# Reordering the scalar-engine exponentials and narrowing the waits in the mLSTM step loop of the hybrid diffusion step

A Trainium2 kernel in raw Bass, reviewed for correctness before it was run.

## The reference

~~~python
import jax, jax.numpy as jnp
from jax import lax
import numpy as np
D_MODEL = 1024
BATCH = 1
SEQ = 128
DEPTH = 2
DEC_BATCH = 1
DEC_SEQ = 512
PAST_LEN = 128
GRID_W = 64
ML_HEADS = 4
ML_HEAD_DIM = 128
ML_WIDTH = ML_HEADS * ML_HEAD_DIM
ML_CHUNK = 64
CV_WIDTH = 512
CV_TAPS = 3
NA_HEADS = 8
NA_HEAD_DIM = 64
NA_WIDTH = NA_HEADS * NA_HEAD_DIM
NA_WIN_ROWS = 8
NA_WIN_COLS = 16
NA_QBLOCK = 16
NA_KBAND = 32
N_BRANCH = 3
N_EXPERTS = 16
EC_CAPACITY_FACTOR = 2
MOE_FF = 1024
ROPE_BASE = 10000.0
NORM_EPS = 1e-6
PROJ_SIZES = (ML_WIDTH, ML_WIDTH, ML_WIDTH, ML_WIDTH, 2 * ML_HEADS, 2 * ML_HEADS,
              CV_WIDTH, CV_WIDTH, CV_WIDTH, NA_WIDTH, NA_WIDTH, NA_WIDTH, N_BRANCH * D_MODEL)
PROJ_WIDTH = sum(PROJ_SIZES)
kernel_name = 'hybrid_mlstm_conv_natten_ec_diffusion_step'
def rmsnorm(x, g):
    xf = x.astype(jnp.float32)
    y = xf * lax.rsqrt(jnp.mean(xf * xf, axis=-1, keepdims=True) + NORM_EPS)
    return (y * g.astype(jnp.float32)).astype(x.dtype)
def head_rms(x, g):
    return rmsnorm(x, g)
def modulation(cvec, w, b):
    m = jax.nn.silu(cvec) @ w + b
    return jnp.split(m, 6, axis=-1)
def rope_1d(x, pos):
    half = x.shape[-1] // 2
    freqs = ROPE_BASE ** (-jnp.arange(half, dtype=jnp.float32) / half)
    ang = pos[:, None] * freqs[None, :]
    cos = jnp.cos(ang)[None, :, None, :]
    sin = jnp.sin(ang)[None, :, None, :]
    x1, x2 = x[..., :half], x[..., half:]
    return jnp.concatenate([x1 * cos - x2 * sin, x1 * sin + x2 * cos], axis=-1).astype(x.dtype)
def rope_2d(x):
    t = jnp.arange(x.shape[1])
    row = (t // GRID_W).astype(jnp.float32)
    col = (t % GRID_W).astype(jnp.float32)
    half = x.shape[-1] // 2
    return jnp.concatenate([rope_1d(x[..., :half], row), rope_1d(x[..., half:], col)], axis=-1)
def mlstm_chunk_scan(q, k, v, ig, lf, c0, n0, m0):
    bsz, n_tok, n_h, d = q.shape
    n_chunk = n_tok // ML_CHUNK
    def chunks4(a):
        return a.reshape(bsz, n_chunk, ML_CHUNK, n_h, a.shape[-1]).transpose(1, 0, 3, 2, 4)
    def chunks3(a):
        return a.reshape(bsz, n_chunk, ML_CHUNK, n_h).transpose(1, 0, 3, 2)
    lower = jnp.tril(jnp.ones((ML_CHUNK, ML_CHUNK), dtype=bool))
    def step(carry, xs):
        c_prev, n_prev, m_prev = carry
        qc, kc, vc, ic, fc = xs
        b = jnp.cumsum(fc, axis=-1)
        dlog = jnp.where(lower, b[..., :, None] - b[..., None, :] + ic[..., None, :], -jnp.inf)
        m_t = jnp.maximum(b + m_prev[..., None], jnp.max(dlog, axis=-1))
        inter = jnp.exp(b + m_prev[..., None] - m_t)
        s = jnp.einsum('bhtd,bhsd->bhts', qc, kc) * jnp.exp(dlog - m_t[..., None])
        num = inter[..., None] * jnp.einsum('bhtd,bhdv->bhtv', qc, c_prev) + jnp.einsum('bhts,bhsv->bhtv', s, vc)
        den = inter * jnp.einsum('bhtd,bhd->bht', qc, n_prev) + jnp.sum(s, axis=-1)
        h = num / jnp.maximum(jnp.abs(den), jnp.exp(-m_t))[..., None]
        m_new = m_t[..., -1]
        w_end = jnp.exp(b[..., -1:] - b + ic - m_new[..., None])
        decay = jnp.exp(b[..., -1] + m_prev - m_new)
        c_new = decay[..., None, None] * c_prev + jnp.einsum('bhs,bhsd,bhsv->bhdv', w_end, kc, vc)
        n_new = decay[..., None] * n_prev + jnp.einsum('bhs,bhsd->bhd', w_end, kc)
        return (c_new, n_new, m_new), h
    (c_f, n_f, m_f), hs = lax.scan(step, (c0, n0, m0),
                                   (chunks4(q), chunks4(k), chunks4(v), chunks3(ig), chunks3(lf)))
    h = hs.transpose(1, 0, 3, 2, 4).reshape(bsz, n_tok, n_h, d)
    return h, c_f, n_f, m_f
def mlstm_bidir(q, k, v, ig, lf, c0, n0, m0):
    rev = lambda a: jnp.flip(a, axis=1)
    h_f, cf, nf, mf = mlstm_chunk_scan(q, k, v, ig[:, :, 0], lf[:, :, 0], c0[:, 0], n0[:, 0], m0[:, 0])
    h_b, cb, nb, mb = mlstm_chunk_scan(rev(q), rev(k), rev(v), rev(ig[:, :, 1]), rev(lf[:, :, 1]),
                                       c0[:, 1], n0[:, 1], m0[:, 1])
    return (h_f + rev(h_b), jnp.stack([cf, cb], axis=1), jnp.stack([nf, nb], axis=1),
            jnp.stack([mf, mb], axis=1))
def short_conv(x, w):
    pad = CV_TAPS // 2
    xp = jnp.pad(x, ((0, 0), (pad, pad), (0, 0)))
    n = x.shape[1]
    return sum(xp[:, j:j + n] * w[j] for j in range(CV_TAPS))
def na_context(q, k, v):
    s = jnp.einsum('bqhd,bkhd->bhqk', q, k, preferred_element_type=jnp.float32) * NA_HEAD_DIM ** -0.5
    p = jax.nn.softmax(s, axis=-1)
    return jnp.einsum('bhqk,bkhd->bqhd', p.astype(v.dtype), v)
def na_latent(q, k, v, ck, cv, rpb):
    bsz, n_tok, n_h, dh = q.shape
    rows = n_tok // GRID_W
    kh = min(NA_WIN_ROWS, rows)
    ncb = GRID_W // NA_QBLOCK
    scale = NA_HEAD_DIM ** -0.5
    qb = q.reshape(bsz, rows, ncb, NA_QBLOCK, n_h, dh)
    kg = k.reshape(bsz, rows, GRID_W, n_h, dh)
    vg = v.reshape(bsz, rows, GRID_W, n_h, dh)
    r = jnp.arange(rows)
    row_idx = jnp.clip(r - NA_WIN_ROWS // 2, 0, rows - kh)[:, None] + jnp.arange(kh)[None, :]
    col_start = jnp.clip(jnp.arange(GRID_W) - NA_WIN_COLS // 2, 0, GRID_W - NA_WIN_COLS)
    band_start = jnp.clip(col_start[::NA_QBLOCK], 0, GRID_W - NA_KBAND)
    band_idx = band_start[:, None] + jnp.arange(NA_KBAND)[None, :]
    ri = row_idx[:, :, None, None]
    bi = band_idx[None, None]
    k_blk = kg[:, ri, bi]
    v_blk = vg[:, ri, bi]
    sw = jnp.einsum('brnqhd,brinjhd->bhrnqij', qb, k_blk, preferred_element_type=jnp.float32) * scale
    qcol = jnp.arange(ncb)[:, None] * NA_QBLOCK + jnp.arange(NA_QBLOCK)[None, :]
    qs = col_start[qcol]
    kcol = band_idx[:, None, :]
    valid = (kcol >= qs[..., None]) & (kcol < qs[..., None] + NA_WIN_COLS)
    dr = row_idx - r[:, None] + NA_WIN_ROWS - 1
    dc = jnp.clip(kcol - qcol[..., None] + NA_WIN_COLS - 1, 0, 2 * NA_WIN_COLS - 2)
    bias = rpb[:, dr[:, None, None, :, None], dc[None, :, :, None, :]]
    sw = jnp.where(valid[:, :, None, :], sw + bias[None].astype(jnp.float32), -jnp.inf)
    sc = jnp.einsum('brnqhd,bmhd->bhrnqm', qb, ck, preferred_element_type=jnp.float32) * scale
    n_win = kh * NA_KBAND
    joint = jnp.concatenate([sw.reshape(sw.shape[:5] + (n_win,)), sc], axis=-1)
    p = jax.nn.softmax(joint, axis=-1).astype(v.dtype)
    pw = p[..., :n_win].reshape(sw.shape)
    pc = p[..., n_win:]
    out = (jnp.einsum('bhrnqij,brinjhd->brnqhd', pw, v_blk)
           + jnp.einsum('bhrnqm,bmhd->brnqhd', pc, cv))
    return out.reshape(bsz, n_tok, n_h, dh)
def token_mixer(h, ml_state, na_ctx, w_in, b_in, ml_fbias, ml_out_g, cv_w, na_q_g, na_k_g,
                w_pa, w_pb, w_pc, w_o):
    latent = na_ctx is not None
    bsz, n_tok, _ = h.shape
    f32 = jnp.float32
    p = h @ w_in + b_in
    (mq, mk, mv, mo, mi, mf, cb, cc, ch, nq, nk, nv, gt) = jnp.split(
        p, np.cumsum(PROJ_SIZES)[:-1].tolist(), axis=-1)
    ml_heads = lambda a: a.reshape(bsz, n_tok, ML_HEADS, ML_HEAD_DIM).astype(f32)
    mq, mk, mv = ml_heads(mq), ml_heads(mk), ml_heads(mv)
    if latent:
        mq, mk = rope_2d(mq), rope_2d(mk)
    mk = mk * ML_HEAD_DIM ** -0.5
    ig = mi.reshape(bsz, n_tok, 2, ML_HEADS).astype(f32)
    lf = jax.nn.log_sigmoid(mf.reshape(bsz, n_tok, 2, ML_HEADS).astype(f32) + ml_fbias.astype(f32))
    h_ml, c_s, n_s, m_s = mlstm_bidir(mq, mk, mv, ig, lf, ml_state[0], ml_state[1], ml_state[2])
    y_ml = head_rms(h_ml, ml_out_g.reshape(ML_HEADS, ML_HEAD_DIM)).reshape(
        bsz, n_tok, ML_WIDTH).astype(h.dtype) * jax.nn.sigmoid(mo)
    y_cv = cb * short_conv(cc * ch, cv_w)
    na_heads = lambda a: a.reshape(bsz, n_tok, NA_HEADS, NA_HEAD_DIM)
    nq = head_rms(na_heads(nq), na_q_g)
    nk = head_rms(na_heads(nk), na_k_g)
    nv = na_heads(nv)
    if latent:
        y_na = na_latent(nq, nk, nv, na_ctx[0], na_ctx[1], na_ctx[2])
    else:
        y_na = na_context(nq, nk, nv)
    y_na = y_na.reshape(bsz, n_tok, NA_WIDTH)
    g = jax.nn.sigmoid(gt.reshape(bsz, n_tok, N_BRANCH, D_MODEL))
    merged = g[:, :, 0] * (y_ml @ w_pa) + g[:, :, 1] * (y_cv @ w_pb) + g[:, :, 2] * (y_na @ w_pc)
    return merged @ w_o, (c_s, n_s, m_s), nk, nv
def expert_choice_ffn(h, w_router, w_gate, w_up, w_down):
    bsz, n_tok, d = h.shape
    cap = EC_CAPACITY_FACTOR * n_tok // N_EXPERTS
    aff = jax.nn.softmax((h @ w_router).astype(jnp.float32), axis=-1)
    gate, idx = lax.top_k(jnp.swapaxes(aff, 1, 2), cap)
    xg = jax.vmap(lambda hb, ib: hb[ib])(h, idx)
    a = jnp.einsum('becd,edf->becf', xg, w_gate)
    u = jnp.einsum('becd,edf->becf', xg, w_up)
    y = jnp.einsum('becf,efd->becd', jax.nn.silu(a) * u, w_down) * gate[..., None].astype(h.dtype)
    return jax.vmap(lambda yb, ib: jnp.zeros((n_tok, d), h.dtype).at[ib.reshape(-1)].add(
        yb.reshape(-1, d)))(y, idx)
def setup_inputs(seed: int = 0) -> dict:
    key = jax.random.key(seed)
    ks = jax.random.split(key, 32)
    def nrm(i, shape, s=1.0):
        return jax.random.normal(ks[i], shape, jnp.float32) * s
    return {
        'x_prompt': nrm(0, (BATCH, SEQ, D_MODEL)),
        'x_sample': nrm(1, (DEC_BATCH, DEC_SEQ, D_MODEL)),
        'c': nrm(2, (DEC_BATCH, D_MODEL)),
        'cache_ctx_k': nrm(3, (DEC_BATCH, DEPTH, PAST_LEN, NA_HEADS, NA_HEAD_DIM)),
        'cache_ctx_v': nrm(4, (DEC_BATCH, DEPTH, PAST_LEN, NA_HEADS, NA_HEAD_DIM)),
        'state_mlstm_c': nrm(5, (DEC_BATCH, DEPTH, 2, ML_HEADS, ML_HEAD_DIM, ML_HEAD_DIM), 0.3),
        'state_mlstm_n': nrm(6, (DEC_BATCH, DEPTH, 2, ML_HEADS, ML_HEAD_DIM), 0.3),
        'state_mlstm_m': jax.random.uniform(ks[7], (DEC_BATCH, DEPTH, 2, ML_HEADS), jnp.float32, 0.0, 3.0),
        'c_ctx': nrm(8, (D_MODEL,)),
        'ada_w': nrm(9, (DEPTH, D_MODEL, 6 * D_MODEL), 0.3 * D_MODEL ** -0.5),
        'ada_b': nrm(10, (DEPTH, 6 * D_MODEL), 0.02),
        'norm1_g': 1.0 + nrm(11, (DEPTH, D_MODEL), 0.02),
        'norm2_g': 1.0 + nrm(12, (DEPTH, D_MODEL), 0.02),
        'w_in': nrm(13, (DEPTH, D_MODEL, PROJ_WIDTH), D_MODEL ** -0.5),
        'b_in': nrm(14, (DEPTH, PROJ_WIDTH), 0.02),
        'ml_fbias': 3.0 + nrm(15, (DEPTH, 2, ML_HEADS), 0.5),
        'ml_out_g': 1.0 + nrm(16, (DEPTH, ML_WIDTH), 0.02),
        'cv_w': nrm(17, (DEPTH, CV_TAPS, CV_WIDTH), CV_TAPS ** -0.5),
        'na_q_g': 1.0 + nrm(18, (DEPTH, NA_HEAD_DIM), 0.02),
        'na_k_g': 1.0 + nrm(19, (DEPTH, NA_HEAD_DIM), 0.02),
        'na_rpb': nrm(20, (DEPTH, NA_HEADS, 2 * NA_WIN_ROWS - 1, 2 * NA_WIN_COLS - 1), 0.02),
        'w_pa': nrm(21, (DEPTH, ML_WIDTH, D_MODEL), ML_WIDTH ** -0.5),
        'w_pb': nrm(22, (DEPTH, CV_WIDTH, D_MODEL), CV_WIDTH ** -0.5),
        'w_pc': nrm(23, (DEPTH, NA_WIDTH, D_MODEL), NA_WIDTH ** -0.5),
        'w_o': nrm(24, (DEPTH, D_MODEL, D_MODEL), D_MODEL ** -0.5),
        'w_router': nrm(25, (DEPTH, D_MODEL, N_EXPERTS), D_MODEL ** -0.5),
        'w_gate': nrm(26, (DEPTH, N_EXPERTS, D_MODEL, MOE_FF), D_MODEL ** -0.5),
        'w_up': nrm(27, (DEPTH, N_EXPERTS, D_MODEL, MOE_FF), D_MODEL ** -0.5),
        'w_down': nrm(28, (DEPTH, N_EXPERTS, MOE_FF, D_MODEL), MOE_FF ** -0.5),
    }
def reference(x_prompt, x_sample, c, cache_ctx_k, cache_ctx_v, state_mlstm_c, state_mlstm_n,
              state_mlstm_m, c_ctx, ada_w, ada_b, norm1_g, norm2_g, w_in, b_in, ml_fbias, ml_out_g,
              cv_w, na_q_g, na_k_g, na_rpb, w_pa, w_pb, w_pc, w_o, w_router, w_gate, w_up, w_down):
    f32 = jnp.float32
    xp, xs = x_prompt, x_sample
    bp = xp.shape[0]
    ks_l, vs_l, cs_l, ns_l, ms_l = [], [], [], [], []
    for l in range(DEPTH):
        lw = (w_in[l], b_in[l], ml_fbias[l], ml_out_g[l], cv_w[l], na_q_g[l], na_k_g[l],
              w_pa[l], w_pb[l], w_pc[l], w_o[l])
        sh1, sc1, gt1, sh2, sc2, gt2 = modulation(c_ctx, ada_w[l], ada_b[l])
        zero_state = (jnp.zeros((bp, 2, ML_HEADS, ML_HEAD_DIM, ML_HEAD_DIM), f32),
                      jnp.zeros((bp, 2, ML_HEADS, ML_HEAD_DIM), f32),
                      jnp.zeros((bp, 2, ML_HEADS), f32))
        mix, (cst, nst, mst), nk, nv = token_mixer(
            rmsnorm(xp, norm1_g[l]) * (1 + sc1) + sh1, zero_state, None, *lw)
        xp = xp + gt1 * mix
        xp = xp + gt2 * expert_choice_ffn(rmsnorm(xp, norm2_g[l]) * (1 + sc2) + sh2,
                                          w_router[l], w_gate[l], w_up[l], w_down[l])
        ks_l.append(nk)
        vs_l.append(nv)
        cs_l.append(cst.astype(xp.dtype))
        ns_l.append(nst.astype(xp.dtype))
        ms_l.append(mst.astype(xp.dtype))
        sh1, sc1, gt1, sh2, sc2, gt2 = [m[:, None, :] for m in modulation(c, ada_w[l], ada_b[l])]
        ml_state = (state_mlstm_c[:, l].astype(f32), state_mlstm_n[:, l].astype(f32),
                    state_mlstm_m[:, l].astype(f32))
        mix, _, _, _ = token_mixer(rmsnorm(xs, norm1_g[l]) * (1 + sc1) + sh1, ml_state,
                                   (cache_ctx_k[:, l], cache_ctx_v[:, l], na_rpb[l]), *lw)
        xs = xs + gt1 * mix
        xs = xs + gt2 * expert_choice_ffn(rmsnorm(xs, norm2_g[l]) * (1 + sc2) + sh2,
                                          w_router[l], w_gate[l], w_up[l], w_down[l])
    new_ctx_k = jnp.stack(ks_l, axis=1)
    new_ctx_v = jnp.stack(vs_l, axis=1)
    new_mlstm_c = jnp.stack(cs_l, axis=1)
    new_mlstm_n = jnp.stack(ns_l, axis=1)
    new_mlstm_m = jnp.stack(ms_l, axis=1)
    return (xp, xs, new_ctx_k, new_ctx_v, new_mlstm_c, new_mlstm_n, new_mlstm_m)
_drawn_inputs = setup_inputs
def setup_inputs(seed=0):
    import zlib
    import numpy as np
    out = dict(_drawn_inputs(seed))
    spreads = {}
    factors = {'cache_ctx_k': 6.441,
     'cache_ctx_v': 5.195,
     'state_mlstm_c': 3.768,
     'state_mlstm_n': 7.507,
     'state_mlstm_m': 7.651,
     'norm2_g': 8.0,
     'ml_out_g': 8.0,
     'na_q_g': 8.0,
     'na_k_g': 2.914,
     'na_rpb': 8.0}
    for name, (base, spread) in spreads.items():
        noise = np.random.default_rng([zlib.crc32(name.encode()), seed]).standard_normal(out[name].shape)
        drawn = base * np.exp(spread * noise) if base else spread * noise
        out[name] = __import__('jax').numpy.asarray(drawn.astype(out[name].dtype))
    for name, factor in factors.items():
        out[name] = (out[name] * factor).astype(out[name].dtype)
    return out
~~~

## The kernel before

This version passed the check below.

Parts that the change does not touch are left out, as marked.

~~~python
import concourse.bass as bass
from concourse import mybir
from contextlib import ExitStack
import numpy as np
F32 = mybir.dt.float32
F32R = mybir.dt.float32r
ALU = mybir.AluOpType
ACT = mybir.ActivationFunctionType
AX = mybir.AxisListType
P = 128
D = 1024
KD = D // P
DEPTH = 2
TP, TS = 128, 512
T = TP + TS
HALF = T // 2
NTILE = T // P
GRID = 64
ROWS = TS // GRID
HM = 4
HN, DN = 8, 64
WB = 512
KB = WB // P
NBLK, QB, KBAND = 4, 16, 32
NE, FF = 16, 1024
CAP_P, CAP_S = 2 * TP // NE, 2 * TS // NE
CAP = CAP_S + CAP_P
NPAIR = NE // 2
EPS = 1e-6
ML_SCALE = float(P) ** -0.5
BAND0 = [min(max(16 * n - 8, 0), GRID - KBAND) for n in range(NBLK)]
WINK = ROWS * KBAND
NKEY = WINK + P
C_MQ, C_MK, C_MV, C_MO, C_G = 0, 512, 1024, 1536, 2048
C_CB, C_CC, C_CH = 2064, 2576, 3088
C_NQ, C_NK, C_NV, C_GT = 3600, 4112, 4624, 5136
PROJ = C_GT + 3 * D
Q_ADAB, Q_G1, Q_G2, Q_BIN = 0, 48, 56, 64
Q_OG, Q_CW, Q_GQ, Q_GK, Q_M0, Q_N0 = 128, 132, 144, 145, 146, 154
Q_BV = 162
NPRM = Q_BV + 2 * WB
B_MQ, B_MK, B_MO, B_CB, B_CC, B_CH, B_NQ, B_NK, B_GT = 0, 4, 12, 16, 20, 24, 28, 32, 40
K_ID, K_ONE, K_BLK, K_ROT, K_COS, K_SIN = 0, 128, 256, 384, 512, 1024
K_TRI, K_MASK, K_IOTA = 1536, 1792, 1920
NCONST = 1984
NSLOT = 4
CHUNK = 2048
CC = CHUNK // KD
ADA_CHUNKS = 6 * D // CC
GC = P
(R_G, R_MQ, R_MK, R_MV, R_MO, R_NQ, R_NK, R_NV) = range(ADA_CHUNKS, ADA_CHUNKS + 16, 2)
R_CONV = R_NV + 2
R_MERGE = R_CONV + 6
R_O = R_MERGE + 18
R_END = R_O + 4
R_EXP = -(-R_END // NSLOT) * NSLOT
EXP_CHUNKS = 12
PAIR_CHUNKS = 2 * EXP_CHUNKS
SPLITS = list(range(R_G, R_MERGE)) + [R_MERGE + 3 * (g // 2) + 2 * (g % 2) for g in range(12)]
MIX_SPLITS = len(SPLITS)
SPLIT_LAYER = MIX_SPLITS + NPAIR * PAIR_CHUNKS
# ... lines 62 to 64 left out
SLOT_LAYER = [slot_uses(R_EXP + NPAIR * PAIR_CHUNKS + s) for s in range(NSLOT)]
# ... lines 66 to 70 left out
def step_program(nc, xT, cond, const, prm, rowp, biasT, ckT, cv, c0, ada_w, w_in, w_pa, w_pb, w_pc,
                 w_o, w_router, w_gate, w_up, w_down, yT, new_k, new_v, new_cn, new_m, nv_dram, x_dram):
    with ExitStack() as ctx:
        def sb(name, shape, dtype=F32):
            return ctx.enter_context(nc.sbuf_tensor(name, shape, dtype))
        def signal(name, per_layer, unit=1):
            return Signal(ctx.enter_context(nc.semaphore(name)), per_layer, unit)
        def semaphore(name):
            return ctx.enter_context(nc.semaphore(name))
# ... lines 80 to 82 left out
        with nc.sbuf_tensor("x", [P, KD, T], F32) as x:
            pass
        h_hi = sb("h_hi", [P, KD, T], F32R)
        with nc.sbuf_tensor("h", [P, KD, T], F32) as h:
            pass
        h_lo = sb("h_lo", [P, KD, T], F32R)
        cst = sb("cst", [P, NCONST])
        par = sb("par", [P, NPRM])
        rowpar = sb("rowpar", [8, 4])
        silu_c = sb("silu_c", [P, KD, 2])
# ... lines 93 to 95 left out
        eps = sb("eps", [P, 1])
        acol = sb("acol", [P, 2, NTILE, 8])
        wr = sb("wr", [P, KD, NE])
        gq = sb("gq", [P, 1])
# ... lines 100 to 104 left out
        ARENA, FF_WORDS = 21760, 13312
        arena_space = ExitStack()
        arena = arena_space.enter_context(nc.sbuf_tensor("arena", [P, ARENA], F32))
# ... lines 108 to 113 left out
        ctx.enter_context(nc.sbuf_tensor("arena_rest", [P, ARENA - FF_WORDS - 4 * 2 * KD * CAP], F32))
        ps = ctx.enter_context(nc.psum_tensor("ps", [P, 8, 512], F32))
# ... lines 116 to 134 left out
        Y_TOP = ARENA - KB * T
# ... lines 136 to 144 left out
        W_AT = 11520
# ... lines 146 to 151 left out
        qi = view(W_AT + 4096, 2, TS)
        emm = view(W_AT + 5120, 2, TS)
        c0s = view(W_AT + 6144, 8, P)
        num = view(W_AT + 7168, TS)
# ... lines 156 to 165 left out
        NA_C = 14080
# ... lines 167 to 188 left out
        pick_s = ff(7936, NTILE - 1, 2, CAP_S)
        pick_p = ff(8448, 2, 32)
        gated_s = ff(8512, NTILE - 1, 2, CAP_S)
        gated_p = ff(9024, 2, 32)
        scat_s = ff(9088, TS)
        scat_p = ff(9600, TP)
        silu_t = ff(9728, 512)
        y_s = ff(10240, D)
        y_p = ff(11264, D)
        act_row = ff(12288, 2, 512)
        slot_landed = [semaphore(f"slot{s}_landed") for s in range(NSLOT)]
        slot_used = [semaphore(f"slot{s}_used") for s in range(NSLOT)]
        start_in = semaphore("start_in")
        cond_ready = semaphore("cond_ready")
        consts_set = semaphore("consts_set")
        params_in = signal("params_in", 4, 16)
        mod_row_ps = signal("mod_row_ps", ADA_CHUNKS // 2)
        mod_row_copied = signal("mod_row_copied", ADA_CHUNKS // 2)
        mod_ps = signal("mod_ps", 1)
        mod_ready = signal("mod_ready", 1)
        scale_ready = signal("scale_ready", 2)
        x_sq = signal("x_sq", 2 * KD)
        x_ss = signal("x_ss", 2)
        x_root = signal("x_root", 2)
        x_normed = signal("x_normed", 2 * KD)
        h_ready = signal("h_ready", 2 * KD)
        h_split = signal("h_split", KD)
        x_saved = signal("x_saved", 1, 16)
        x_back = signal("x_back", 1, 16)
        layer_x = signal("layer_x", 1)
        unit_full = signal("unit_full", 1)
        act_emptied = signal("act_emptied", 1)
        dve_emptied = signal("dve_emptied", 1)
        rows_ready = signal("rows_ready", 1)
        lf_abs = signal("lf_abs", 1)
        lf_log = signal("lf_log", 1)
        acol_ps = signal("acol_ps", 1)
        acol_ready = signal("acol_ready", 1)
        roped = signal("roped", 2 * HM)
        st_ready = signal("st_ready", 2 * HM)
        bc_ready = signal("bc_ready", 16)
        am_ready = signal("am_ready", 16)
        z_ready = signal("z_ready", 16)
        e_ready = signal("e_ready", 40)
        w_ready = signal("w_ready", 40)
        qi_ready = signal("qi_ready", 8)
        nd_ready = signal("nd_ready", 16)
        h_done = signal("h_done", 16)
        num_copied = signal("num_copied", 16)
        den_read = signal("den_read", 16)
        ktok_ps = signal("ktok_ps", 1)
        ktok_ready = signal("ktok_ready", 1)
        vw_ready = signal("vw_ready", 8)
        state_ps = signal("state_ps", 8)
        state_copied = signal("state_copied", 8)
        state_out = signal("state_out", 3, 16)
        sq_ready = signal("sq_ready", 12)
        root_ready = signal("root_ready", 12)
        head_normed = signal("head_normed", 12)
        mo_ready = signal("mo_ready", KB)
        yml_ready = signal("yml_ready", KB)
        nv_staged = signal("nv_staged", NTILE)
        nv_stored = [signal("nv_even_stored", 3, 16), signal("nv_odd_stored", 2, 16)]
        newk_out = signal("newk_out", 1, 16)
        bias_zeroed = signal("bias_zeroed", 1)
        ctx_in = signal("ctx_in", 2, 16)
        band_in = [signal(f"band_in{b}", 4, 16) for b in range(2)]
        bias_in = [signal(f"bias_in{b}", 4, 16) for b in range(2)]
        bias_ready = signal("bias_ready", 8)
        score_ps = signal("score_ps", 40)
        score_max = signal("score_max", 10)
        prob_exp = signal("prob_exp", 40)
        prob_ready = signal("prob_ready", 40)
        probT_ps = signal("probT_ps", 40)
        probT_ready = signal("probT_ready", 40)
        att_ps = signal("att_ps", 5)
        att_copied = signal("att_copied", 5)
        cc_ready = signal("cc_ready", KB)
        conv_done = signal("conv_done", KB)
        gate_ready = signal("gate_ready", 24)
        merged_ready = signal("merged_ready", 24)
        x_mixed = signal("x_mixed", KD)
        tok_ps = signal("tok_ps", 10)
        tok_copied = signal("tok_copied", 10)
        logit_ps = signal("logit_ps", 1)
# ... lines 274 to 295 left out
        hi_ready = semaphore("hi_ready")
        hi_used = [semaphore(f"hi{b}_used") for b in range(2)]
        lo_used = [semaphore(f"lo{b}_used") for b in range(2)]
# ... lines 299 to 302 left out
        stored = semaphore("stored")
        pe_passed = semaphore("pe_passed")
        dve_passed = semaphore("dve_passed")
        pool_passed = semaphore("pool_passed")
# ... lines 307 to 311 left out
        U_G = unit("dve", 2)
        U_MQ, U_RQ = unit("act", HM), unit("dve", HM)
        U_MK, U_RK = unit("act", HM), unit("dve", HM)
        U_MV = unit("dve", NTILE)
        U_MO = unit("act", KB)
        U_NORM = unit("act", HM)
        U_NQ, U_NK = unit("act", KB), [unit("act", 2)]
        U_SQ = unit("act", KB)
        U_NK.append(unit("act", 2))
        U_SK = unit("act", KB)
        U_NV = unit("dve", NTILE)
        U_CV = unit("cv", 3 * KB)
        U_MG = unit("mg", 2 * 3 * KD)
        U_WO = unit("dve", KD)
# ... lines 326 to 347 left out
        SEG = [(0, TP), (TP, T)]
# ... lines 349 to 404 left out
        def _(pool):
# ... lines 406 to 424 left out
            with pool.Fori(0, DEPTH) as l:
                pool.dma_start(x_dram, x[:, :, :]).then_inc(x_saved.sem, 16)
                pool.dma_start(par[:, :], prm[l, :, :]).then_inc(params_in.sem, 16)
                pool.dma_start(rowpar[:, :], rowp[l, :, :]).then_inc(params_in.sem, 16)
                pool.dma_start(wr[:, :, :], w_router[l, :, :].rearrange("(k p) e -> p k e", p=P))\
# ... lines 430 to 442 left out
                pool.dma_start(new_cn[l, :, :, :].rearrange("g d v -> d g v"), cout).then_inc(state_out.sem, 16)
                pool.wait_ge(*h_done.at(l, 16))
                pool.sem_inc(pool_passed, 1)
                pool.dma_start(cks[:, :, :], ckT[l, :, :].rearrange("(j p) t -> p j t", p=P)).then_inc(ctx_in.sem, 16)
# ... lines 447 to 510 left out
        def _(pe):
# ... lines 512 to 617 left out
            def mlstm(l):
# ... lines 619 to 628 left out
                def broadcasts(s):
                    g, hd, d = steps[s]
                    lo, hi = SEG[g]
                    if s:
                        pe.wait_ge(*w_ready.at(l, e_before[s]))
                        pe.wait_ge(*am_ready.at(l, s))
                    pick = ident[0:8, d * HM + hd:d * HM + hd + 1].to_broadcast([8, P])
                    pe.matmul(ps[:, 4, 0:hi - lo], pick, rowB[0:8, d, lo:hi], start=True, stop=True)
                    pe.matmul(ps[:, 5, 0:hi - lo], pick, rowM[0:8, d, lo:hi], start=True, stop=True)\
                        .then_inc(bc_ready.sem, 1)
                def sums(s):
# ... lines 640 to 642 left out
                    if s:
                        pe.wait_ge(*num_copied.at(l, s))
                        pe.wait_ge(*den_read.at(l, s))
                    for j, (i, t0, t1) in enumerate(tiles):
                        pe.wait_ge(*w_ready.at(l, e_before[s] + j + 1))
# ... lines 648 to 652 left out
                    if g:
                        pe.wait_ge(*qi_ready.at(l, s - 8 + 1))
                        pe.matmul(ps[:, 6, :], c0s[:, d * HM + hd, :], qi[:, s % 2, :], start=False, stop=True)
                        last = pe.matmul(ps[:, 7, :],
                                         par[:, Q_N0 + d * HM + hd:Q_N0 + d * HM + hd + 1].to_broadcast([P, P]),
                                         qi[:, s % 2, :], start=False, stop=True)
                    last.then_inc(nd_ready.sem, 1)
# ... lines 660 to 893 left out
                        if e == 0 and not first:
                            pe.wait_ge(context_added.sem, n)
                        turn_act(0)
                    if c == 9:
                        turn_act(1)
                    if e == 0 and c == 9:
                        turn_scatter(n)
                    if e == 1 and not last_pair and 7 <= c <= 9:
                        gather(n + 1, c - 7)
            def pair(l, i, first=False, last_pair=False):
                pe.wait_ge(xg_ready.sem, 3 * (l * NPAIR + i) + 3)
                for e in range(2):
                    expert(l, i, e, first, last_pair)
            for s in range(NSLOT):
                pe.sem_inc(slot_used[s], 1)
            for b in range(2):
                pe.sem_inc(hi_used[b], 1)
                pe.sem_inc(lo_used[b], 1)
            pe.wait_ge(cond_ready, 1)
            with pe.Fori(0, DEPTH) as l:
                modulation(l)
                x_sums(l, 0)
                for j in range(2):
                    b, hi, lo = split_chunk(l, R_G + j, GC)
                    split_unit(l, U_G + j, hi, lo, 0, fresh=(j == 0))
                    leave(b)
                project(l, R_MQ, range(U_MQ, U_MQ + KB))
                rope_rows(l, U_RQ, mq, 0)
                project(l, R_MK, range(U_MK, U_MK + KB))
                rope_rows(l, U_RK, mk, HM)
                project_tokens(l, R_MV, U_MV)
                pe.wait_ge(*rows_ready.at(l, 1))
                pe.wait_ge(*emptied(l, U_MV + NTILE - 1))
                pe.wait_ge(*roped.at(l, 2 * HM))
                pe.sem_inc(pe_passed, 1)
                for d in range(2):
                    for t in range(NTILE):
                        last = pe.transpose(ps[:, 0, (d * NTILE + t) * 8:(d * NTILE + t + 1) * 8],
                                            rowA[0:8, d, t * P:(t + 1) * P], ident[0:8, 0:8])
                last.then_inc(acol_ps.sem, 1)
                pe.wait_ge(*acol_ready.at(l, 1))
                mlstm(l)
                pe.wait_ge(*h_done.at(l, 16))
                project(l, R_MO, range(U_MO, U_MO + KB))
                head_sums(l, U_NORM, 0, ones, ml_tmp)
                project(l, R_NQ, range(U_NQ, U_NQ + KB))
                project(l, R_NK, range(U_NK[0], U_NK[0] + 2))
                head_sums(l, U_SQ, HM, blkones, na_tmp)
                project(l, R_NK + 1, range(U_NK[1], U_NK[1] + 2))
                head_sums(l, U_SK, HM + KB, blkones, ml_tmp)
                project_tokens(l, R_NV, U_NV)
                pe.wait_ge(*head_normed.at(l, 12))
                pe.wait_ge(*emptied(l, U_NV + NTILE - 1))
                attention(l)
                pe.wait_ge(*att_copied.at(l, 5))
                convolution(l)
                merge(l)
                mix_out(l)
                pe.wait_ge(*x_mixed.at(l, KD))
                x_sums(l, 1)
                pe.wait_ge(*h_ready.at(l, 2 * KD))
                route(l)
                pe.wait_ge(*tok_copied.at(l, 10))
                pe.wait_ge(*posT_ready.at(l, 1))
                for j in range(3):
                    gather(l * NPAIR, j)
                pair(l, 0, first=True)
                with pe.Fori(1, NPAIR - 1) as i:
                    pair(l, i)
                pair(l, NPAIR - 1, last_pair=True)
                spread_context(l * NPAIR + NPAIR - 1)
                for dt in range(KD):
                    spread(l * NPAIR + NPAIR - 1, dt)
                pe.wait_ge(x_added.sem, (l + 1) * KD * NPAIR)
                pe.wait_ge(context_added.sem, (l + 1) * NPAIR)
        @block.scalar
        def _(act):
            def gathered_hi(n, j):
                w = 3 if j < 2 else 2
                act.wait_ge(gather_ps.sem, 3 * n + j + 1)
                act.activation(xg_hi[:, 3 * j:3 * j + w, :, :].rearrange("p a e c -> p (a e c)"),
                               ps[:, 2 + j, 0:w * 2 * CAP], ACT.Copy).then_inc(xg_hi_ready.sem, 1)
            def outputs(m, e, half):
                act.wait_ge(down_ps.sem, 2 * m + half + 1)
                act.activation(y_s[64 * e:64 * e + CAP_S, half * 512:(half + 1) * 512],
# ... lines 979 to 1010 left out
            def norm_x(l, r):
                act.wait_ge(*x_ss.at(l, r + 1))
                act.activation(cols(rstd[:, :]), ps[:, 2:4, 0:HALF], ACT.Sqrt, bias=eps[:, :], scale=1.0 / D)\
                    .then_inc(x_root.sem, 1)
                act.wait_ge(*scale_ready.at(l, 2))
                a, b0 = (a1, 0) if r == 0 else (a2, 24)
                for k in range(KD):
                    act.wait_ge(*x_normed.at(l, r * KD + k + 1))
                    for g, (lo, hi) in enumerate(SEG):
                        last = act.activation(h[:, k, lo:hi], h[:, k, lo:hi], ACT.Identity,
                                              bias=mod[:, b0 + k, g:g + 1], scale=a[:, k, g:g + 1])
                    if r == 0:
                        act.drain()
# ... lines 1024 to 1026 left out
                    last.then_inc(h_ready.sem, 1)
            def empty(l, u, out, bias, func=ACT.Identity, scale=1.0):
                act.wait_ge(*unit_full.at(l, u + 1))
                return act.activation(cols(out), pair_ps(u), func, bias=bias, scale=scale)\
                    .then_inc(act_emptied.sem, 1)
            def empty_queries(l, u, out, bias):
                act.wait_ge(*unit_full.at(l, u + 1))
                b = bank(u)
                act.activation(out[:, 0:TP], ps[:, b, 0:TP], ACT.Identity, bias=bias)
                blocks = out[:, TP:T].rearrange("p (n r c) -> p r n c", n=NBLK, r=ROWS)
                cut = (HALF - TP) // GRID
                for r0, r1, src in ((0, cut, ps[:, b, TP:HALF]), (cut, ROWS, ps[:, b + 1, 0:HALF])):
                    src = src.rearrange("p (r n c) -> p r n c", n=NBLK, c=QB)
                    for r in range(r0, r1):
                        last = act.activation(blocks[:, r, :, :], src[:, r - r0, :, :], ACT.Identity, bias=bias)
                last.then_inc(act_emptied.sem, 1)
            def bcol(i):
                return par[:, Q_BIN + i:Q_BIN + i + 1]
            def head_roots(l, u0, tmp, scale):
                for i in range(KB):
                    empty(l, u0 + i, tmp[:, i, :], eps[:, :], ACT.Sqrt, scale)
                    act.drain()
                    act.sem_inc(root_ready.sem, 1)
            def mlstm(l):
                def copy_num(s):
                    n = TS if steps[s][0] else TP
                    act.wait_ge(*nd_ready.at(l, s + 1))
                    if s:
                        act.wait_ge(*h_done.at(l, s))
                    act.activation(num[:, 0:n], ps[:, 6, 0:n], ACT.Copy).then_inc(num_copied.sem, 1)
                for s, (g, hd, d) in enumerate(steps):
                    if s == 8:
                        copy_num(7)
                        act.wait_ge(*ktok_ps.at(l, 1))
                        act.activation(ktok, ps[:, 0, :].rearrange("p (a b) -> p a b", a=HM), ACT.Copy,
                                       scale=ML_SCALE).then_inc(ktok_ready.sem, 1)
                        for c in range(8):
                            act.wait_ge(*state_ps.at(l, c + 1))
                            act.activation(cout[:, c, :], ps[:, 1 + c % 2, 0:129], ACT.Copy)\
                                .then_inc(state_copied.sem, 1)
                    if s == 9:
                        act.wait_ge(*state_out.at(l, 3))
                    lo, hi = SEG[g]
                    n = hi - lo
                    act.wait_ge(*bc_ready.at(l, s + 1))
                    act.wait_ge(*z_ready.at(l, s + 1))
                    if s >= 2:
                        act.wait_ge(*nd_ready.at(l, s - 1))
                        act.wait_ge(*h_done.at(l, s - 1))
                    if g:
                        act.activation(qi[:, s % 2, :], ps[:, 4, :], ACT.Exp,
                                       bias=par[:, Q_M0 + d * HM + hd:Q_M0 + d * HM + hd + 1])
                    else:
                        end = TP - 1 if d == 0 else 0
                        act.activation(wend[:, d * HM + hd:d * HM + hd + 1], ps[:, 4, end:end + 1], ACT.Exp,
                                       bias=acol[:, d, 0, d * HM + hd:d * HM + hd + 1])
                    act.activation(emm[:, s % 2, 0:n], ps[:, 5, 0:n], ACT.Exp, scale=-1.0).then_inc(am_ready.sem, 1)
                    for i, t0, t1 in stiles(g, d):
                        bias = acol[:, d, lo // P + i, d * HM + hd:d * HM + hd + 1]
                        dg = i * P
                        last = act.activation(wmat[:, s % 2, i, dg:dg + P], wmat[:, s % 2, i, dg:dg + P], ACT.Exp,
                                              bias=bias)
                        a, b = (dg + P, t1) if d == 0 else (t0, dg)
                        if b > a:
                            last = act.activation(wmat[:, s % 2, i, a:b], ps[:, 4, a:b], ACT.Exp, bias=bias)
                        last.then_inc(e_ready.sem, 1)
                    if s and s != 8:
                        copy_num(s - 1)
                copy_num(15)
            def attention(l):
                def exp(s, a):
                    w = TP if asteps[s][0] is None else NKEY
                    if a == 0:
                        act.wait_ge(*score_max.at(l, s + 1))
                    act.activation(prob[:, s % 2, a, 0:w], prob[:, s % 2, a, 0:w], ACT.Exp,
                                   bias=mx[:, s % 2, a:a + 1], accum_out=rs[:, s % 2, a:a + 1])\
                        .then_inc(prob_exp.sem, 1)
                def copy(s, a):
                    w = TP if asteps[s][0] is None else NKEY
                    r = 4 * s + a
                    act.wait_ge(*probT_ps.at(l, r + 1))
                    act.activation(probT[:, r % 2, 0:w], ps[:, 4 + r % 2, 0:w], ACT.Copy)\
                        .then_inc(probT_ready.sem, 1)
                for s in range(11):
                    for a in range(4):
                        if s < 10:
                            exp(s, a)
                        if s:
                            copy(s - 1, a)
            act.wait_ge(start_in, 48)
            act.activation(silu_c[:, :, :], silu_c[:, :, :], ACT.Silu).then_inc(cond_ready, 1)
            act.wait_ge(consts_set, 1)
            with act.Fori(0, DEPTH) as l:
                act.wait_ge(*params_in.at(l, 4))
                for r in range(ADA_CHUNKS // 2):
                    act.wait_ge(*mod_row_ps.at(l, r + 1))
                    act.activation(mod_row[:, r % 2, :], ps[0:2, 4 + r % 2, :], ACT.Copy)\
                        .then_inc(mod_row_copied.sem, 1)
                square_x(l, 0)
                norm_x(l, 0)
                act.wait_ge(*lf_abs.at(l, 1))
                act.activation(row_t[0:8, :], row_t[0:8, :], ACT.Exp, scale=-1.0)
                act.drain()
                act.activation(row_t[0:8, :], row_t[0:8, :], ACT.Ln, bias=1.0).then_inc(lf_log.sem, 1)
                for i in range(HM):
                    empty(l, U_MQ + i, mq[:, i, :], bcol(B_MQ + i))
                for i in range(HM):
                    empty(l, U_MK + i, mk[:, i, :], bcol(B_MK + i))
                act.wait_ge(*acol_ps.at(l, 1))
                act.activation(acol[:, :, :, :].rearrange("p a b c -> p (a b c)"), ps[:, 0, 0:80], ACT.Copy)\
                    .then_inc(acol_ready.sem, 1)
                act.drain()
                mlstm(l)
                act.wait_ge(*h_done.at(l, 16))
                for i in range(HM):
                    act.activation(ml_tmp[:, i, :], y_ml[:, i, :], ACT.Square).then_inc(sq_ready.sem, 1)
# ... lines 1143 to 1171 left out
                act.wait_ge(*logit_shift.at(l, 1))
                act.activation(aff[:, :, :], aff[:, :, :], ACT.Exp).then_inc(logit_exp.sem, 1)
                for n in range(2 * NTILE):
                    t, half = n // 2, n % 2
# ... lines 1176 to 1188 left out
        def _(dve):
# ... lines 1190 to 1213 left out
                    .then_inc(dve_emptied.sem, 1)
                dve.drain()
                dve.scalar_tensor_tensor(row_t[0:8, :], row_lf[0:8, :], -1.0, row_lf[0:8, :], ALU.mult, ALU.max)\
                    .then_inc(lf_abs.sem, 1)
                dve.wait_ge(*lf_log.at(l, 1))
                dve.scalar_tensor_tensor(row_lf[0:8, :], row_lf[0:8, :], 0.0, row_t[0:8, :], ALU.min, ALU.subtract)
                dve.drain()
                for d in range(2):
                    for g, (lo, hi) in enumerate(SEG):
                        order = slice(lo, hi) if d == 0 else (slice(hi - 1, lo - 1 if lo else None, -1))
                        dve.tensor_tensor_scan(rowB[0:8, d, order], row_lf[0:8, order], row_zero[0:8, order], 0.0,
                                               ALU.add, ALU.add)
                        dve.tensor_tensor_scan(rowM[0:8, d, order], row_lf[0:8, order], row_ig[0:8, order],
                                               rowpar[:, 3:4] if g else 0.0, ALU.add, ALU.max)
                dve.drain()
                for d in range(2):
                    dve.tensor_tensor(rowA[0:8, d, :], row_ig[0:8, :], rowB[0:8, d, :], ALU.subtract)
                dve.drain()
                for d in range(2):
                    last = dve.tensor_tensor(rowB[0:8, d, :], rowB[0:8, d, :], rowM[0:8, d, :], ALU.subtract)
                last.then_inc(rows_ready.sem, 1)
            def mlstm(l):
                def exponents(s):
                    g, hd, d = steps[s]
                    dve.wait_ge(*bc_ready.at(l, s + 1))
                    if s >= 2:
                        dve.wait_ge(*nd_ready.at(l, s - 1))
                    if s == 9:
                        dve.wait_ge(*state_out.at(l, 3))
                    w = wmat[:, s % 2, :, :].rearrange("p a b -> p (a b)")
                    if g == 0:
                        dve.tensor_tensor(w[:, 0:P], ps[:, 4, 0:P], tri(d), ALU.add).then_inc(z_ready.sem, 1)
                    else:
                        dve.tensor_tensor(
                            w[:, 0:1920].rearrange("p (i c) -> p i c", c=640)[:, :, 0:P],
                            ps[:, 4, 0:384].rearrange("p (i c) -> p i c", c=P),
                            tri(d)[:, None, :].to_broadcast([P, 3, P]), ALU.add)
                        dve.tensor_tensor(w[:, 1920:2048], ps[:, 4, 384:512], tri(d), ALU.add)\
                            .then_inc(z_ready.sem, 1)
                def weights(s):
                    g, hd, d = steps[s]
                    if g:
                        dve.wait_ge(*am_ready.at(l, s + 1))
                        dve.tensor_tensor(qi[:, s % 2, :], mq[:, hd, TP:T], qi[:, s % 2, :], ALU.mult)\
                            .then_inc(qi_ready.sem, 1)
                    dve.wait_ge(*st_ready.at(l, s // 2 + 1))
                    for j, (i, t0, t1) in enumerate(stiles(g, d)):
                        dve.wait_ge(*e_ready.at(l, e_before[s] + j + 1))
                        dve.scalar_tensor_tensor(wmat[:, s % 2, i, t0:t1], ps[:, i, t0:t1], ML_SCALE,
                                                 wmat[:, s % 2, i, t0:t1], ALU.mult, ALU.mult)\
                            .then_inc(w_ready.sem, 1)
                def invert(s):
                    n = TS if steps[s][0] else TP
                    e = emm[:, s % 2, 0:n]
                    dve.wait_ge(*am_ready.at(l, s + 1))
                    dve.wait_ge(*nd_ready.at(l, s + 1))
                    dve.scalar_tensor_tensor(e, ps[:, 7, 0:n], -1.0, e, ALU.mult, ALU.max)
                    dve.drain()
                    dve.tensor_tensor(e, ps[:, 7, 0:n], e, ALU.max).then_inc(den_read.sem, 1)
                    dve.drain()
                    dve.reciprocal(e, e)
                def divide(s):
                    g, hd, d = steps[s]
                    lo, hi = SEG[g]
                    n = hi - lo
                    e = emm[:, s % 2, 0:n]
                    dve.drain()
                    dve.wait_ge(*num_copied.at(l, s + 1))
                    if d == 0:
                        dve.tensor_tensor(y_ml[:, hd, lo:hi], num[:, 0:n], e, ALU.mult).then_inc(h_done.sem, 1)
                    else:
                        dve.tensor_tensor(e, num[:, 0:n], e, ALU.mult)
                        dve.drain()
                        dve.tensor_tensor(y_ml[:, hd, lo:hi], y_ml[:, hd, lo:hi], e, ALU.add)\
                            .then_inc(h_done.sem, 1)
                exponents(0)
                for s in range(16):
                    if s == 8:
                        invert(7)
                        divide(7)
                        for c in range(8):
                            hd = c % HM
                            if c >= 2:
                                dve.wait_ge(*state_ps.at(l, c - 1))
                            dve.tensor_scalar(vw[:, c % 2, 0:P], mv[:, 0, hd * P:(hd + 1) * P], wend[:, c:c + 1],
# ... lines 1299 to 1317 left out
            def add_row_bias(l, u, out, at):
                dve.wait_ge(*unit_full.at(l, u + 1))
                return dve.tensor_tensor(out, ps[:, bank(u), :], par[:, Q_BV + at:Q_BV + at + WB], ALU.add)
            def attention(l):
                def maxima(s):
# ... lines 1323 to 1335 left out
                    dve.tensor_scalar(mx[:, s % 2, :], mx[:, s % 2, :], -1.0, None, ALU.mult)\
                        .then_inc(score_max.sem, 1)
                def scale(s):
                    w = TP if asteps[s][0] is None else NKEY
                    dve.wait_ge(*prob_exp.at(l, 4 * s + 4))
# ... lines 1341 to 1357 left out
                for s in range(10):
                    maxima(s)
                    scale(s)
                    if s % 2 == 1 and s >= 3:
                        copy_out(s // 2 - 1)
                copy_out(4)
            def convolution(l):
# ... lines 1365 to 1368 left out
                for j in range(2):
                    for f in range(2):
# ... lines 1371 to 1374 left out
                        dve.wait_ge(*unit_full.at(l, u + 1))
                        dve.scalar_tensor_tensor(cols(ct), pair_ps(u), par[:, Q_BIN + B_CH + i:Q_BIN + B_CH + i + 1],
                                                 cols(cc_t[:, i, :]), ALU.add, ALU.mult).then_inc(dve_emptied.sem, 1)
                        dve.drain()
# ... lines 1379 to 1381 left out
                        for tap_at in range(3):
                            tap = par[:, Q_CW + 4 * tap_at + i:Q_CW + 4 * tap_at + i + 1]
                            for (lo, hi), at in zip(SEG, (tap_at, tap_at + 2)):
                                src = u_pad[:, lo + at:hi + at]
# ... lines 1386 to 1391 left out
                    for f in range(2):
# ... lines 1393 to 1395 left out
                        dve.scalar_tensor_tensor(cols(y_cv[:, i, :]), pair_ps(u),
                                                 par[:, Q_BIN + B_CB + i:Q_BIN + B_CB + i + 1],
                                                 cols(conv_t[:, f, :]), ALU.add, ALU.mult)\
                            .then_inc(dve_emptied.sem, 1)
# ... lines 1400 to 1541 left out
            with dve.Fori(0, DEPTH) as l:
                dve.wait_ge(*params_in.at(l, 4))
                dve.wait_ge(*mod_ps.at(l, 1))
                dve.tensor_tensor(mod[:, :, :], ps[:, 0, 0:96].rearrange("p (a b) -> p a b", b=2),
                                  par[:, Q_ADAB:Q_ADAB + 48][:, :, None].to_broadcast([P, 48, 2]), ALU.add)
                dve.tensor_scalar(gq[:, :], par[:, Q_GQ:Q_GQ + 1], DN ** -0.5, None, ALU.mult)
                dve.drain()
                for a, c, g in ((a1, 8, Q_G1), (a2, 32, Q_G2)):
                    dve.scalar_tensor_tensor(a[:, :, :], mod[:, c:c + 8, :], 1.0,
                                             par[:, g:g + 8][:, :, None].to_broadcast([P, 8, 2]),
                                             ALU.add, ALU.mult).then_inc(scale_ready.sem, 1)
                root_x(l, 0)
# ... lines 1554 to 1562 left out
                mlstm(l)
                norm_heads(l, 0, y_ml, ml_tmp, lambda i: par[:, Q_OG + i:Q_OG + i + 1])
                for i in range(KB):
                    dve.drain()
# ... lines 1567 to 1570 left out
                for t in range(NTILE):
                    if t in (0, 2):
                        norm_heads(l, HM + KB, nk, ml_tmp, lambda i: par[:, Q_GK:Q_GK + 1],
                                   range(3) if t == 0 else range(3, 4))
                    if t >= 3:
# ... lines 1576 to 1630 left out
def kernel(**inputs):
# ... lines 1632 to 1673 left out
    for n, v in arrays.items():
        aps.append(nc.dram_tensor(n, v.shape, mybir.dt.from_np(v.dtype), kind="ExternalInput").ap())
    outs = {"yT": (D, T), "new_k": (DEPTH, WB, TP), "new_v": (DEPTH, TP, WB), "new_cn": (DEPTH, 8, P, P + 1), "new_m": (DEPTH, 8, 1)}
    for n, s in outs.items():
        aps.append(nc.dram_tensor(n, s, mybir.dt.float32, kind="ExternalOutput").ap())
    aps.append(nc.dram_tensor("nv_copy", (TS, WB), mybir.dt.float32, kind="Internal").ap())
    aps.append(nc.dram_tensor("x_copy", (P, KD, T), mybir.dt.float32, kind="Internal").ap())
# ... lines 1681 to 1690 left out
~~~

## The change

The change shortens the dependency chain between mLSTM steps. The scalar engine no longer waits for the division of step s-2 before it starts the query-decay and weight exponentials of step s; only the `exp(-m)` written to `emm` needs that wait, so it moves to the end of the step. A new signal, `qe_ready`, lets the vector engine scale `qi` without waiting for `emm`. After the last step the tensor engine waits only until PSUM has been read (`num_copied`, `den_read`), so the `mo` projection can start while the last division still runs in SBUF.

~~~diff
--- before.py
+++ after.py
@@ -227,8 +227,9 @@
         roped = signal("roped", 2 * HM)
         st_ready = signal("st_ready", 2 * HM)
         bc_ready = signal("bc_ready", 16)
         am_ready = signal("am_ready", 16)
+        qe_ready = signal("qe_ready", 16)
         z_ready = signal("z_ready", 16)
         e_ready = signal("e_ready", 40)
         w_ready = signal("w_ready", 40)
         qi_ready = signal("qi_ready", 8)
@@ -932,9 +933,10 @@
                                             rowA[0:8, d, t * P:(t + 1) * P], ident[0:8, 0:8])
                 last.then_inc(acol_ps.sem, 1)
                 pe.wait_ge(*acol_ready.at(l, 1))
                 mlstm(l)
-                pe.wait_ge(*h_done.at(l, 16))
+                pe.wait_ge(*num_copied.at(l, 16))
+                pe.wait_ge(*den_read.at(l, 16))
                 project(l, R_MO, range(U_MO, U_MO + KB))
                 head_sums(l, U_NORM, 0, ones, ml_tmp)
                 project(l, R_NQ, range(U_NQ, U_NQ + KB))
                 project(l, R_NK, range(U_NK[0], U_NK[0] + 2))
@@ -1071,17 +1073,17 @@
                     act.wait_ge(*bc_ready.at(l, s + 1))
                     act.wait_ge(*z_ready.at(l, s + 1))
                     if s >= 2:
                         act.wait_ge(*nd_ready.at(l, s - 1))
-                        act.wait_ge(*h_done.at(l, s - 1))
                     if g:
                         act.activation(qi[:, s % 2, :], ps[:, 4, :], ACT.Exp,
-                                       bias=par[:, Q_M0 + d * HM + hd:Q_M0 + d * HM + hd + 1])
+                                       bias=par[:, Q_M0 + d * HM + hd:Q_M0 + d * HM + hd + 1])\
+                            .then_inc(qe_ready.sem, 1)
                     else:
                         end = TP - 1 if d == 0 else 0
                         act.activation(wend[:, d * HM + hd:d * HM + hd + 1], ps[:, 4, end:end + 1], ACT.Exp,
-                                       bias=acol[:, d, 0, d * HM + hd:d * HM + hd + 1])
-                    act.activation(emm[:, s % 2, 0:n], ps[:, 5, 0:n], ACT.Exp, scale=-1.0).then_inc(am_ready.sem, 1)
+                                       bias=acol[:, d, 0, d * HM + hd:d * HM + hd + 1])\
+                            .then_inc(qe_ready.sem, 1)
                     for i, t0, t1 in stiles(g, d):
                         bias = acol[:, d, lo // P + i, d * HM + hd:d * HM + hd + 1]
                         dg = i * P
                         last = act.activation(wmat[:, s % 2, i, dg:dg + P], wmat[:, s % 2, i, dg:dg + P], ACT.Exp,
@@ -1089,8 +1091,11 @@
                         a, b = (dg + P, t1) if d == 0 else (t0, dg)
                         if b > a:
                             last = act.activation(wmat[:, s % 2, i, a:b], ps[:, 4, a:b], ACT.Exp, bias=bias)
                         last.then_inc(e_ready.sem, 1)
+                    if s >= 2:
+                        act.wait_ge(*h_done.at(l, s - 1))
+                    act.activation(emm[:, s % 2, 0:n], ps[:, 5, 0:n], ACT.Exp, scale=-1.0).then_inc(am_ready.sem, 1)
                     if s and s != 8:
                         copy_num(s - 1)
                 copy_num(15)
             def attention(l):
@@ -1252,9 +1257,9 @@
                             .then_inc(z_ready.sem, 1)
                 def weights(s):
                     g, hd, d = steps[s]
                     if g:
-                        dve.wait_ge(*am_ready.at(l, s + 1))
+                        dve.wait_ge(*qe_ready.at(l, s + 1))
                         dve.tensor_tensor(qi[:, s % 2, :], mq[:, hd, TP:T], qi[:, s % 2, :], ALU.mult)\
                             .then_inc(qi_ready.sem, 1)
                     dve.wait_ge(*st_ready.at(l, s // 2 + 1))
                     for j, (i, t0, t1) in enumerate(stiles(g, d)):
~~~

## The check

The check is the build for the chip, then a run in the instruction-level simulator with its race detector on. The run must end, and the outputs must be finite and agree with the reference within bounds. The ways it can end:

A. it passes
B. a data race: two accesses to the same memory (SBUF, PSUM or DRAM) that nothing orders, a PSUM bank conflict among them
C. a semaphore race: a wait that different increments can meet, or an increment or clear that is not ordered with a wait and can change what the wait sees
D. deadlock or hang: instructions wait on each other for ever, whether the build finds the cycle, the simulator stops, or the run times out
E. NaN or inf turns up in an output or on the way
F. wrong values: finite, but they differ from the reference by more than the check allows
G. a read of memory that was never written or still holds another tile's data, or an access out of bounds
H. the build refuses the kernel: no space, an operand or instruction that the hardware rules do not allow, or a check of the builder such as low-precision accumulation
I. the chip stops the program with an error

## The review, before the run

Step order is read from `SEG`, `steps` and `s // 2`: steps 0–7 are the context segment, 8–15 the latent one, and buffers alternate on `s % 2`.

**What the early `h_done.at(l, s - 1)` wait protected on ScalarE.**
- `emm[s%2]`: `divide(s-2)` reads and, for d == 1, rewrites it. The wait still stands directly before the `emm` activation. Safe.
- `qi[s%2]`: its last readers are the matmuls of `sums(s-2)`. The remaining `nd_ready.at(l, s - 1)` orders them. VectorE's in-place multiply came earlier still, because PE waited on `qi_ready`.
- `wmat[s%2]`: PE read it in `sums(s-2)`, and VectorE wrote it in `weights(s-2)` before `w_ready`. Both are covered by `nd_ready` s-1. The diagonal of step s is covered by `z_ready`.
- `num`: `copy_num` has its own `h_done.at(l, s)`. Unchanged.
- `wend`: the vw stage reads it after `weights(7)`, whose `e_ready` waits follow every `wend` write in ScalarE order.

**`am_ready`, now last in the step.**
- PE `broadcasts(s)` overwrites banks 4 and 5 after `w_ready` `e_before[s]` and `am_ready` s. Bank 5 is read only by the `emm` activation, which carries that increment. Bank 4 reads finish before `e_ready`, hence before `w_ready`.
- `invert(s)` still waits `am_ready` s+1 before it touches `emm`.
- `weights(s)` needs only `qi`, and now waits `qe_ready` s+1. That increment sits on the activation that writes `qi`.

**Counts.** `qe_ready` gets one increment per step in either branch, so 16 per layer, matching `signal("qe_ready", 16)`. Waits use 9..16, and ScalarE is the only producer. `num_copied` gets 7 (steps 0–6), one for step 7 at s == 8, 7 (steps 8–14) and the final `copy_num(15)`: 16. `den_read` gets one per `invert`, and its declared count is 16. One more semaphore leaves the total under the 256 on the core, of which some are reserved, by the visible list.

**Deadlock.** Take step s. The weight exponentials need bc, z and nd of s-2. `emm` needs `divide(s-2)`, which the old code required even earlier. `broadcasts(s+1)` already waited on all of `weights(s)`, hence all `e_ready` of step s, so putting `am_ready` behind `e_ready` adds no new edge. `invert(s)` needs `nd_ready` s+1, which also follows `weights(s)`. At s == 8, `copy_num(7)` has already waited `h_done` 7. At s == 9, `h_done` 8 comes from `divide(7)`, which VectorE issues before the vw work. No cycle.

**The PE exit from mLSTM deserves the least trust**, because `project(l, R_MO, ...)` may now write any bank while `divide(15)` runs.
- Banks 0–3: last read by `weights(15)`, whose `w_ready` PE consumed in `sums(15)`.
- Bank 4: ScalarE reads end before `e_ready`; the VectorE read precedes `z_ready`.
- Bank 5: `emm` of step 15 precedes `copy_num(15)`, and `invert(15)` waits on it.
- Bank 6: `num_copied` 16 is on the copy itself.
- Bank 7: `den_read` 16 is on the second read; the first was drained.

The Trainium skill's PSUM page says simultaneous access by two engines to one bank and quadrant is an error; these two waits close every such pair. The rest of `divide(15)` uses only SBUF (`num`, `emm`, `y_ml`), and PE cannot write SBUF.

**Others who might have relied on PE having waited.** ScalarE still waits `h_done` 16 before squaring `y_ml`. Pool waits it before `pool_passed` and the `cks` load into the old region. VectorE rewrites `y_ml` behind `root_ready`, which ScalarE raises after its own `h_done` wait. The squares that `head_sums` consumes come from ScalarE after its own `h_done` wait.

**The state stage aliases** are guarded by `state_out` at s == 9 on both engines, ahead of the writes as before. Moving `emm` later can only add order there.

**Numerics.** The same operations run on the same values, so outputs should be unchanged. No new shapes, dtypes or unwritten reads appear.

The remaining risk is in hidden lines: the tail of the VectorE loop and the `head_sums` waits.

A 0.90, B 0.04, C 0.01, D 0.02, E 0.005, F 0.01, G 0.005, H 0.005, I 0.005.

Forecast: A

## The result

The version passed the check.

## Which parts matter

Each of these was run through the same check:

- the change without its part at lines 936 to 936 (from `pe.wait_ge(*h_done.at(l, 16))`) of the kernel before: passed the check
- the change without its part at lines 1075 to 1078 (from `act.wait_ge(*h_done.at(l, s - 1))`) of the kernel before: deadlocked ("DeadlockException: Deadlock detected! / simulate(): machine quiescent with 6 timeline(s) still parked — deadlock: /   core 0 I-1733: parked on SemWait { wait: SyncWait { sync_type: semaphore, id: 144, ant_name: Some("h_done"), wait_mode: sem_ge_reg, wait_value: None, wait_reg: Some("Pool_tmp_1730") }, receive_overhead_ns: 8 }")
- the change without its part at lines 1082 to 1083 (from `bias=acol[:, d, 0, d * HM + hd:d * HM + hd + 1])`) of the kernel before: failed with a data race ("RaceCondition: Single-core race (core 0) / WRITE(arena) without proper synchronization with prior op WRITE(arena) which is Activation instruction #59, but this WRITE is only synchronized with Activation instructions through #57. / Prior Instruction I-13312 : ACT Activation out=[dt.float32@arena_set+16640:[[21760, 128], [1, 128]]] in=[dt.float32@ps_set+2560:[[4096, 128], [1, 128]], 0, -1, 0] func=ActivationFunctionType.Exp  update:S[am_ready]++1")

## Why

The full change passed, so the question is what holds each place where a wait was moved or weakened.

**`emm[s%2]`.** `divide(s-2)` on VectorE uses the slot, and ScalarE writes it again in step s. The wait `act.wait_ge(*h_done.at(l, s - 1))` now stands directly before `act.activation(emm[:, s % 2, 0:n], ps[:, 5, 0:n], ACT.Exp, scale=-1.0)`, so the reuse is still ordered. In the other direction, `invert(s)` waits `am_ready` s+1, which works only with exactly one `am_ready` increment per step.

The run without lines 1082 to 1083 breaks that. It keeps the old `emm` activation and also the new one, so each step writes `emm` twice and adds 2 to `am_ready`. It also lacks the `qe_ready` increment on `wend`. In step 0 the early write already satisfies `invert(0)`. The late write follows the last `e_ready` increment of step 0.

The tool reported a write race on `arena+16640`, which is `W_AT + 5120 = 11520 + 5120`, the start of `emm` slot 0. The prior writer was an Exp of `ps+2560` (bank 5) with `update:S[am_ready]++1`. The second writer and its engine are not printed. A pair comes from the code: the early activation against the late one, which follows it on ScalarE with no wait or drain between. The numbers fit this pair. In step 0 VectorE has waited for `e_ready`, which sits on an activation after the early `emm` write, so it would be ordered past that write. The message leaves one instruction between #57 and #59, as the `wend` activation does before the early `emm` write. That identification is inference.

**`qi[s%2]`.** `weights(s)` multiplies it in place. The increment of `qe_ready` sits on the activation that writes it, and `dve.wait_ge(*qe_ready.at(l, s + 1))` follows. Steps 0–7 give 8 increments on `wend` and steps 8–15 give 8 on `qi`, so the waits for 9 to 16 can all be met.

The run without lines 1075 to 1078 removes the increments on `qi`. In code order, the `qi` activation of step 8 comes first on ScalarE and increments nothing. `weights(8)` on VectorE then waits for 9, while the semaphore stops at 8. Steps 8 to 15 cannot finish, and Pool, later in its own order at `pool.wait_ge(*h_done.at(l, 16))`, waits for divisions that never come. The message prints a parked `h_done` wait with a Pool register. The other five parked timelines are not printed.

That run also restores the early `h_done` wait. The code gives no reason for that wait to hang, since the old version had it and passed.

Dropping only the increment on `wend` was not run; the run without lines 1082 to 1083 dropped it together with doubling `emm`, and the race is what was reported. By the same count `qe_ready` could not pass 8 in the first layer.

**`wmat[s%2]` and `qi` without the early `h_done`.** Their earlier readers are the matmuls of `sums(s-2)`, and `act.wait_ge(*nd_ready.at(l, s - 1))` remains. Dropping that wait as well was not run.

**Banks 4 and 5.** `broadcasts(s)` waits `w_ready` for all earlier weights and `am_ready` s. The `emm` activation is now the last bank-4-or-5 reader of its step on ScalarE, so one `am_ready` increment covers both banks' ScalarE reads. No wait stands between the weight exponentials and `e_ready`, so placing `emm` after them holds back no `e_ready` increment of its own step, and the run found no deadlock.

**The exit to `project(l, R_MO, ...)`.** `num_copied` 16 is on the copy out of bank 6. `den_read` 16 is on the second read of bank 7, after a drain. The last read of bank 5 precedes `copy_num(15)` on ScalarE. The remainder of `divide(15)` uses SBUF only.

The run that keeps `pe.wait_ge(*h_done.at(l, 16))` also passed, so this part is not needed for correctness. The full version shows that the weaker pair is enough under the check. Waiting on only one of the two was not run.

**Not settled.** No run isolates the new place of the `emm` activation or the switch from `am_ready` to `qe_ready` in `weights`. Some buffer layouts and bank numbers are in lines left out. No timing is shown, so any speed gain is unknown.

## On a chip

The pass leaves open whether the earlier start of the `mo` projection ever overlaps a PSUM access on a chip. The Trainium skill's PSUM page says that two engines on one bank and quadrant at once raise an error, and in the code the waits on `num_copied` and `den_read` close the pairs that are visible. Nothing shown is a chip run.

## The review in hindsight

The forecast was right. The deciding steps were the count "`qe_ready` gets one increment per step in either branch, so 16 per layer", and the finding that the wait before the `emm` activation still guards the only buffer that needed that `h_done` wait (`num` has its own in `copy_num`).

The run without the `qi` increment confirms that the count matters: with 8 increments a wait for 9 never ends. The run with the old `emm` activation left in shows that a second `emm` write in a step races; it does not show separately what the doubled `am_ready` count or the missing `wend` increment would do. The review did state that `invert(s)` waits `am_ready` s+1, but did not say that this depends on exactly one increment per step.

It gave the least trust to the tensor engine's exit. That place was closed correctly bank by bank, and the run with the old wait there passed too. The two failures among the runs came from parts of the change inside the step.

One sentence is too short: "Moving `emm` later can only add order there." The change also removes the `h_done` wait ahead of the `qi` and `wmat` writes, which is less order. Visible code closes it: at s == 8 `copy_num(7)` waits `h_done` 7, and at s == 9 ScalarE waits `state_out`, which follows the state work that VectorE issues after `divide(7)`.

## What to carry to other kernels

When one wait is split or moved, list every buffer it protected and find the wait that now orders each reuse; here only `emm` still needed the moved `h_done` wait. When a semaphore counts steps, check that each branch increments it exactly once: eight increments against a wait for nine deadlocked. An extra producer in a step can be as harmful as a missing one: here the second `emm` write, with no wait or drain between it and the first, ended as a data race.
